# A change to a kernel

A Trainium2 kernel in Tile for eight cores. Each change is traced through the code before it is run; then its result is given, and at the end why.

## The inputs

From the reference program:

~~~python
D_MODEL = 1024
BATCH = 1
SEQ = 256
DEPTH = 2
CHUNK = 64
N_A = DEPTH // 2
N_B = DEPTH - N_A
N_DENSE = (DEPTH + 1) // 2
N_MOE = DEPTH // 2
GMLP_CHUNK = 128
A_FFN = 6 * D_MODEL
A_HALF = A_FFN // 2
A_GROUPS = 8
A_GROUP_DIM = A_HALF // A_GROUPS
B_HEAD_DIM = 64
B_HEADS = D_MODEL // B_HEAD_DIM
Q_BLOCK = 128
D_FF = ((8 * D_MODEL // 3 + 255) // 256) * 256
N_EXPERTS = 8
TOP_K = 2
D_EXPERT = 7 * D_MODEL // 2
RMS_EPS = 1e-6
NEG_INF = -1e30
kernel_name = "yoco_gmlp_fox_moe_trunk"
_drawn_inputs = setup_float32
def setup_float32(seed: int = 0) -> dict:
    key = jax.random.key(0)
    ks = jax.random.split(key, 24)
    def dense(k, shape, fan_in, s=1.0):
        return jax.random.normal(k, shape, jnp.float32) * (s * fan_in ** -0.5)
    def gain(k, shape):
        return 1.0 + 0.02 * jax.random.normal(k, shape, jnp.float32)
    return {
        "x": jax.random.normal(ks[0], (BATCH, SEQ, D_MODEL), jnp.float32),
        "a_norm_g": gain(ks[1], (N_A, D_MODEL)),
        "a_w_in": dense(ks[2], (N_A, D_MODEL, A_FFN), D_MODEL),
        "a_v_norm_g": gain(ks[3], (N_A, A_HALF)),
        "a_w_spatial": dense(ks[4], (N_A, A_GROUPS, GMLP_CHUNK, GMLP_CHUNK), GMLP_CHUNK, 0.5),
        "a_b_spatial": 1.0 + 0.1 * jax.random.normal(ks[5], (N_A, A_GROUPS, GMLP_CHUNK), jnp.float32),
        "a_w_out": dense(ks[6], (N_A, A_HALF, D_MODEL), A_HALF),
        "f_norm_g": gain(ks[7], (N_DENSE, D_MODEL)),
        "f_w_in": dense(ks[8], (N_DENSE, D_MODEL, 2 * D_FF), D_MODEL),
        "f_w_out": dense(ks[9], (N_DENSE, D_FF, D_MODEL), D_FF),
        "kv_norm_g": gain(ks[10], (D_MODEL,)),
        "kv_w": dense(ks[11], (D_MODEL, 2 * D_MODEL + B_HEADS), D_MODEL),
        "kv_b_f": 4.0 + 0.1 * jax.random.normal(ks[12], (B_HEADS,), jnp.float32),
        "k_norm_g": gain(ks[13], (B_HEAD_DIM,)),
        "b_norm_g": gain(ks[14], (N_B, D_MODEL)),
        "b_w_in": dense(ks[15], (N_B, D_MODEL, 2 * D_MODEL), D_MODEL),
        "q_norm_g": gain(ks[16], (N_B, B_HEAD_DIM)),
        "b_w_out": dense(ks[17], (N_B, D_MODEL, D_MODEL), D_MODEL),
        "m_norm_g": gain(ks[18], (N_MOE, D_MODEL)),
        "m_w_router": dense(ks[19], (N_MOE, D_MODEL, N_EXPERTS), D_MODEL),
        "m_w_in": dense(ks[20], (N_MOE, N_EXPERTS, D_MODEL, 2 * D_EXPERT), D_MODEL),
        "m_w_out": dense(ks[21], (N_MOE, N_EXPERTS, D_EXPERT, D_MODEL), D_EXPERT),
    }
def setup_float32(seed=0):
    import zlib
    import numpy as np
    out = dict(_drawn_inputs(seed))
    spreads = {}
    factors = {'a_v_norm_g': 3.438,
     'kv_norm_g': 8.0,
     'kv_b_f': 3.807,
     'k_norm_g': 5.066,
     'b_norm_g': 4.507,
     'q_norm_g': 8.0,
     'm_norm_g': 2.68}
    for name, (base, spread) in spreads.items():
        noise = np.random.default_rng([zlib.crc32(name.encode()), seed]).standard_normal(out[name].shape)
        drawn = base * np.exp(spread * noise) if base else spread * noise
        out[name] = __import__('jax').numpy.asarray(drawn.astype(out[name].dtype))
    for name, factor in factors.items():
        out[name] = (out[name] * factor).astype(out[name].dtype)
    return out
def setup_inputs():
    return {k: jnp.asarray(v).astype(jnp.bfloat16) for k, v in setup_float32(0).items()}
~~~

## The kernel

This version passes the check below.

~~~python
import numpy as np
import concourse.bass as bass
from concourse import mybir
F32 = mybir.dt.float32
BF = mybir.dt.bfloat16
F16 = mybir.dt.float16
AF = mybir.ActivationFunctionType
OP = mybir.AluOpType
AX = mybir.AxisListType
GROUPS = [list(range(8))]
EPS = 1e-6
NEG = -1e30
CAP = 96
def input_shard_spec():
    e = ("core_a", "core_b", "hbm")
    return {
        "a_v_norm_g": (None, e),
        "a_w_spatial": (None, e, None, None),
        "a_b_spatial": (None, e, None),
        "a_w_out": (None, e, None),
        "f_norm_g": (None, e),
        "f_w_out": (None, e, None),
        "kv_b_f": (e,),
        "b_w_out": (None, None, e),
        "m_norm_g": (None, e),
        "m_w_router": (None, e, None),
        "m_w_in": (None, e, None, None),
        "m_w_out": (None, e, None, None),
    }
def kernel(tc, ins, outs):
    nc = tc.nc
    V, S, G, PE, SP = nc.vector, nc.scalar, nc.gpsimd, nc.tensor, nc.sync
    pid = SP.partition_id()
    out = outs[0]
    from contextlib import ExitStack
    es = ExitStack()
    psum = es.enter_context(tc.psum_pool(name="psum", bufs=1))
    P0 = es.enter_context(tc.sbuf_pool(name="p0", bufs=1))
    PW = es.enter_context(tc.sbuf_pool(name="pw", bufs=1))
    def mm_ps(shape, dt=F32, tag="mm", bufs=4):
        return psum.tile(shape, dt, name="ps_" + tag, tag=tag, bufs=bufs)
    loads = []
    def load(dst, src, depth=3, q=None):
        i = (q or SP).dma_start(out=dst, in_=src)
        if depth is None:
            return i
        loads.append(i)
        if len(loads) > depth:
            tc.add_manual_dep(
                i.ins, loads[-1 - depth].ins.name,
                mybir.DependencyInfo(mybir.DependencyClass.Sync, mybir.DependencyReason.DATA),
                reason="bound the loads in flight",
            )
        return i
    def after(inst, anchor):
        tc.add_manual_dep(
            inst.ins, anchor.ins.name,
            mybir.DependencyInfo(mybir.DependencyClass.NoSync, mybir.DependencyReason.SCHED_ONLY),
            reason="order on the engine",
        )
        return inst
    ea = ExitStack()
    PK = ea.enter_context(tc.sbuf_pool(name="pk", bufs=1))
    eb = ExitStack()
    PA = eb.enter_context(tc.sbuf_pool(name="pa", bufs=1))
    S.preload_act_table_set("gelu_and_others")
    xtok = PA.tile([128, 2, 1024], BF, name="xtok", tag="snd1")
    x2 = ins["x"][0].rearrange("(c p) d -> p c d", p=128)
    wvs = [PW.tile([128, 4, 384], BF, name="wv%d" % i, tag="wi%s6" % "ab"[i]) for i in range(2)]
    wus = [PW.tile([128, 4, 384], BF, name="wu%d" % i, tag="wi%s7" % "ab"[i]) for i in range(2)]
    win = ins["a_w_in"][0].rearrange("(k p) n -> p k n", p=128)
    small = PA.tile([128, 8], BF, name="ga_bf")
    wsp = PA.tile([128, 128], BF, name="wsp")
    bsp = PA.tile([128, 128], BF, name="bsp")
    gvb = PA.tile([128, 3], BF, name="gvb")
    awo01 = PW.tile([128, 2, 1024], BF, name="awo01", tag="wod0")
    awo2 = PA.tile([128, 1, 1024], BF, name="awo2")
    awo = [awo01[:, 0, :], awo01[:, 1, :], awo2[:, 0, :]]
    awo_s = ins["a_w_out"][0].rearrange("(k p) n -> p k n", p=128)
    xown = PA.tile([128, 2, 128], BF, name="xown")
    gfb = PA.tile([128, 1], BF, name="gfb")
    gkv = PK.tile([128, 2, 8], BF, name="gkv")
    bfb = PK.tile([128, 2], BF, name="bfb")
    gkq = PK.tile([128, 2], BF, name="gkq")
    gmb = PK.tile([128, 1], BF, name="gmb")
    wrb = PK.tile([128, 8], BF, name="wrb")
    sel = P0.tile([128, 8], F32, name="sel")
    eye8 = nc.inline_tensor(np.eye(8, dtype=np.float32), name="eye8")
    load(xtok[:, 0, :], x2[:, 0, :], None)
    load(small[:], ins["a_norm_g"][0].rearrange("(k p) -> p k", p=128), None, nc.scalar)
    load(wvs[0][:], win[:, 0:4, bass.ds(pid * 384 + 3072, 384)], None)
    load(xtok[:, 1, :], x2[:, 1, :], None, nc.scalar)
    load(wvs[1][:], win[:, 4:8, bass.ds(pid * 384 + 3072, 384)], None)
    load(wus[0][:], win[:, 0:4, bass.ds(pid * 384, 384)], None)
    load(wus[1][:], win[:, 4:8, bass.ds(pid * 384, 384)], None)
    load(wsp[:], ins["a_w_spatial"][0, 0], None)
    load(gvb[:], ins["a_v_norm_g"][0].rearrange("(k p) -> p k", p=128), None)
    load(bsp[:], ins["a_b_spatial"][0, 0, :].partition_broadcast(128), None)
    load(xown[:], x2[:, :, bass.ds(pid * 128, 128)], None)
    for k in range(3):
        load(awo[k], awo_s[:, k, :])
    load(gfb[:], ins["f_norm_g"][0].unsqueeze(1), None)
    load(gkv[:, 0, :], ins["kv_norm_g"][:].rearrange("(k p) -> p k", p=128), None)
    load(gkv[:, 1, :], ins["b_norm_g"][0].rearrange("(k p) -> p k", p=128), None)
    kvraw = PA.tile([128, 8, 514], BF, name="kvraw")
    kv_s = ins["kv_w"][:, :].rearrange("(k p) n -> p k n", p=128)
    bq_s = ins["b_w_in"][0].rearrange("(k p) n -> p k n", p=128)
    load(kvraw[:, :, 0:128], kv_s[:, :, bass.ds(pid * 128, 128)])
    load(kvraw[:, :, 128:130], kv_s[:, :, bass.ds(pid * 2 + 2048, 2)])
    load(kvraw[:, :, 130:258], kv_s[:, :, bass.ds(pid * 128 + 1024, 128)])
    load(kvraw[:, :, 258:386], bq_s[:, :, bass.ds(pid * 128, 128)])
    load(kvraw[:, :, 386:514], bq_s[:, :, bass.ds(pid * 128 + 1024, 128)])
    fwi = PA.tile([128, 8, 704], BF, name="fwi")
    fwi_s = ins["f_w_in"][0].rearrange("(k p) n -> p k n", p=128)
    for k in range(0, 8, 4):
        load(fwi[:, k:k + 4, 0:352], fwi_s[:, k:k + 4, bass.ds(pid * 352, 352)])
        load(fwi[:, k:k + 4, 352:704], fwi_s[:, k:k + 4, bass.ds(pid * 352 + 2816, 352)])
        if k == 0:
            load(bfb[:], ins["kv_b_f"][:].partition_broadcast(128), None)
    for i in range(2):
        load(gkq[i * 64:i * 64 + 64, 0:1], ins["k_norm_g"][:].unsqueeze(1), None)
        load(gkq[i * 64:i * 64 + 64, 1:2], ins["q_norm_g"][0].unsqueeze(1), None)
    fwo_t = PA.tile([128, 3, 1024], BF, name="fwo")
    fwo = [fwo_t[:, k, :] for k in range(3)]
    KF = [(0, 128), (128, 128), (256, 96)]
    for k, (o, n) in enumerate(KF):
        load(fwo_t[:n, k, :], ins["f_w_out"][0, o:o + n, :])
    load(gmb[:], ins["m_norm_g"][0].unsqueeze(1), None)
    load(wrb[:], ins["m_w_router"][0], None)
    load(sel[:], eye8[bass.ds(pid, 1), :].flatten().partition_broadcast(128), None)
    wo = PK.tile([128, 8, 128], BF, name="wo")
    load(wo[:], ins["b_w_out"][0].rearrange("(k p) n -> p k n", p=128))
    NJ = 14
    wia = [None] * NJ
    wib = [None] * NJ
    mwi = ins["m_w_in"][0, 0].rearrange("(k p) n -> p k n", p=128)
    mwo = ins["m_w_out"][0, 0].rearrange("(k p) n -> p k n", p=128)
    wod = [None] * NJ
    def load_in(j, pool):
        wia[j] = pool.tile([128, 8, 256], BF, name="wia%d" % j, tag="wia%d" % j)
        wib[j] = pool.tile([128, 8, 256], BF, name="wib%d" % j, tag="wib%d" % j)
        for k in (0, 4):
            load(wia[j][:, k:k + 4, :], mwi[:, k:k + 4, j * 256:j * 256 + 256])
            load(wib[j][:, k:k + 4, :], mwi[:, k:k + 4, 3584 + j * 256:3584 + j * 256 + 256])
    def load_out(j, pool, tag=None):
        wod[j] = pool.tile([128, 2, 1024], BF, name="wod%d" % j, tag=tag or "wod%d" % j)
        for k in range(2):
            load(wod[j][:, k, :], mwo[:, 2 * j + k, :])
    NE, NO1 = 8, 1
    for j in range(6):
        load_in(j, PW)
    E = mybir.EngineType
    es.enter_context(tc.manual_schedule(engines={E.PE, E.Activation, E.DVE, E.Pool}))
    nsel = P0.tile([2, 2, 128], F16, name="nsel")
    mh = P0.tile([128, 4], F32, name="mh")
    G.memset(mh[:], -0.5)
    idf = P0.tile([128, 128], F32, name="idf")
    G.memset(idf[:], 0.0)
    G.affine_select(out=idf[:], in_=idf[:], compare_op=OP.not_equal, fill=1.0, base=0, pattern=[[-1, 128]], channel_multiplier=1)
    for i in range(2):
        G.tensor_scalar(nsel[:, i, :], idf[0:2, i:i + 1].to_broadcast([2, 128]), -1.0, None, op0=OP.mult)
    idb = P0.tile([128, 128], BF, name="idb")
    V.tensor_copy(idb[:], idf[:])
    idh = P0.tile([128, 128], F16, name="idh")
    V.tensor_copy(idh[:], idf[:])
    ones = P0.tile([128, 128], F32, name="ones")
    G.memset(ones[:], 1.0)
    tri = P0.tile([128, 128], F32, name="tri")
    G.memset(tri[:], 1.0)
    G.affine_select(out=tri[:], in_=tri[:], compare_op=OP.is_ge, fill=0.0, base=0, pattern=[[1, 128]], channel_multiplier=-1)
    stri = P0.tile([128, 128], F32, name="stri")
    G.memset(stri[:], 1.0)
    G.affine_select(out=stri[:], in_=stri[:], compare_op=OP.is_gt, fill=0.0, base=0, pattern=[[1, 128]], channel_multiplier=-1)
    cmask = P0.tile([128, 128], F32, name="cmask")
    G.memset(cmask[:], 0.0)
    G.affine_select(out=cmask[:], in_=cmask[:], compare_op=OP.is_ge, fill=NEG, base=0, pattern=[[-1, 128]], channel_multiplier=1)
    cmb = P0.tile([128, 128], BF, name="cmb")
    V.tensor_copy(cmb[:], cmask[:])
    iot = P0.tile([128, CAP], F32, name="iot")
    G.iota(iot[:], pattern=[[1, CAP]], base=0, channel_multiplier=0, allow_small_or_imprecise_dtypes=True)
    ga = PA.tile([128, 8], F32, name="ga")
    V.tensor_copy(ga[:], small[:])
    gv = PA.tile([128, 3], F32, name="gv")
    gf = PA.tile([128, 1], F32, name="gf")
    bB = PA.tile([128, 128], F32, name="bB")
    def rstd_of(ss, n, pool, nm):
        r = pool.tile([128, 1], F32, name=nm)
        V.tensor_scalar(r[:], ss, 1.0 / n, EPS, op0=OP.mult, op1=OP.add)
        G.tensor_tensor(r[:], r[:], mh[:, 0:1], op=OP.pow)
        return r
    def bcast_row(r, pool, nm):
        diag = pool.tile([128, 128], F32, name=nm + "_d", tag="diag")
        V.tensor_scalar(diag[:], idf[:], r[:], None, op0=OP.mult)
        ps = mm_ps([128, 128], tag="sm", bufs=2)
        PE.matmul(ps[:], lhsT=ones[:], rhs=diag[:], start=True, stop=True)
        R = pool.tile([128, 128], F32, name=nm, tag="R" + nm[-1])
        S.activation(R[:], ps[:], AF.Copy)
        return R
    class Block:
        def __init__(self, stream, outs):
            self.cm = tc.collective(replica_groups=GROUPS, shared_outs=outs, sems=len(outs), stream=stream)
            self.cc, self.outs, self.open = self.cm.__enter__(), outs, True
        def send(self, i, src, kind, pat):
            inc = self.cc.remote_dma_broadcast_einops(self.outs[i], src, remote_sem=self.cc.sems[i], **{kind: pat})
            self.cc.wait_inc(self.cc.sems[i], inc, acquire=[self.outs[i]])
            if self.open:
                self.cm.__exit__(None, None, None)
                self.open = False
    AG = "R p f -> S p R f"
    A2A = "R p S f -> S p R f"
    wT = PA.tile([128, 128], BF, name="wT")
    xhi = PK.tile([128, 8, 256], F16, name="xhi", tag="big0")
    xlo = PK.tile([128, 8, 256], F16, name="xlo", tag="big1")
    resid = PA.tile([128, 2, 128], F32, name="res0")
    rx = [None, None]
    def x_norm(c):
        scr = PA.tile([128, 1024], F32, name="scr", tag="snd0")
        ssx = PA.tile([128, 1], F32, name="ssx%d" % c)
        S.activation(scr[:], xtok[:, c, :], AF.Square, accum_out=ssx[:])
        rx[c] = rstd_of(ssx[:], 1024, PA, "rx%d" % c)
    def x_tr(c, q):
        sl = slice(c * 128, c * 128 + 128)
        pst = mm_ps([128, 4, 128], BF, tag="sm" if c else "tp", bufs=2)
        for i in range(4):
            k = q * 4 + i
            PE.transpose(pst[:, i, :], xtok[:, c, k * 128:k * 128 + 128], idb[:])
        for i in range(4):
            k = q * 4 + i
            S.activation(xhi[:, k, sl], pst[:, i, :], AF.Copy, scale=ga[:, k:k + 1])
        for i in range(4):
            k = q * 4 + i
            V.scalar_tensor_tensor(xlo[:, k, sl], pst[:, i, :], ga[:, k:k + 1], xhi[:, k, sl], op0=OP.mult, op1=OP.subtract)
    def own_and_w():
        pst = mm_ps([128, 3, 128], BF, tag="tp", bufs=2)
        PE.transpose(pst[:, 2, :], wsp[:], idb[:])
        for c in range(2):
            PE.transpose(pst[:, c, :], xown[:, c, :], idb[:])
        V.tensor_copy(resid[:], pst[:, 0:2, :])
        V.tensor_copy(wT[:], pst[:, 2, :])
        V.memset(wT[64:128, 0:64], 0.0)
    ssa = [PA.tile([128, 8, 1], F32, name="ssa%d" % c) for c in range(2)]
    vg, uu, pv, Rx = [None] * 2, [None] * 2, [None] * 2, [None] * 2
    def v_mm(c, ks):
        sl = slice(c * 128, c * 128 + 128)
        if ks[0] == 0:
            pv[c] = mm_ps([128, 384])
        for k in ks:
            PE.matmul(pv[c][:], lhsT=xhi[:, k, sl], rhs=wvs[k // 4][:, k % 4, :], start=(k == 0), stop=False)
            PE.matmul(pv[c][:], lhsT=xlo[:, k, sl], rhs=wvs[k // 4][:, k % 4, :], start=False, stop=(k == 7))
    def v_act(c):
        vg[c] = PA.tile([128, 384], F32, name="vg%d" % c, tag="vg%d" % c)
        S.activation(vg[c][:], pv[c][:], AF.Gelu, scale=rx[c][:])
        scr = PA.tile([128, 384], F32, name="scr2", tag="snd1")
        ssv = PA.tile([128, 1], F32, name="ssv%d" % c)
        V.scalar_tensor_tensor(scr[:], vg[c][:], 1.0, vg[c][:], op0=OP.mult, op1=OP.mult, accum_out=ssv[:])
        b1.send(c, ssv[:], "repeat", AG)
    def u_part(c, ms):
        sl = slice(c * 128, c * 128 + 128)
        if uu[c] is None:
            uu[c] = PA.tile([128, 3, 128], F32, name="uu%d" % c, tag="uu%d" % c)
        for m in ms:
            ps = mm_ps([128, 128])
            for k in range(8):
                PE.matmul(ps[:], lhsT=wus[k // 4][:, k % 4, m * 128:m * 128 + 128], rhs=xhi[:, k, sl], start=(k == 0), stop=False)
                PE.matmul(ps[:], lhsT=wus[k // 4][:, k % 4, m * 128:m * 128 + 128], rhs=xlo[:, k, sl], start=False, stop=(k == 7))
            up = PA.tile([128, 128], F32, name="up", tag="up", bufs=2)
            V.tensor_tensor(up[:], ps[:], Rx[c][:], op=OP.mult)
            S.activation(uu[c][:, m, :], up[:], AF.Gelu)
    snd = [None, None]
    rcv = [PA.tile([128, 8, 128], F32, name="rcv%d" % c) for c in range(2)]
    hTf = [PA.tile([128, 8, 129], F32, name="fT%d" % c) for c in range(2)]
    b1 = Block("b1", [ssa[0][:], ssa[1][:], rcv[0][:], rcv[1][:], hTf[0][:], hTf[1][:]])
    def out_partial(c, whi, wlo, wmat, kts, hook=None):
        n = len(kts)
        snd[c] = PA.tile([128, 8, 128], F32, name="snd%d" % c, tag="snd%d" % c)
        pss = [mm_ps([128, 2, 128]) for _ in range(4)]
        for ks in (range(n - 1), range(n - 1, n)):
            for hh in range(4):
                if hook is not None and ks[0] == n - 1 and hh in hook:
                    hook[hh]()
                for i in range(2):
                    d = hh * 2 + i
                    for k in ks:
                        kn = kts[k][1]
                        w = wmat[k][:kn, d * 128:d * 128 + 128]
                        PE.matmul(pss[hh][:, i, :], lhsT=w, rhs=whi[:kn, k, :], start=(k == 0 and i == 0), stop=False)
                        PE.matmul(pss[hh][:, i, :], lhsT=w, rhs=wlo[:kn, k, :], start=False, stop=(k == n - 1 and i == 1))
                if ks[0] == n - 1:
                    S.copy(snd[c][:, hh * 2:hh * 2 + 2, :], pss[hh][:])
    rv = [None, None]
    def v_norm(c, ssa):
        ssum = PA.tile([128, 1], F32, name="ssum%d" % c)
        V.tensor_reduce(ssum[:], ssa[:, :, 0], axis=AX.X, op=OP.add)
        rv[c] = rstd_of(ssum[:], 3072, PA, "rv%d" % c)
    def mid_v(c):
        vhi = PA.tile([128, 3, 128], F16, name="vhi%d" % c)
        vlo = PA.tile([128, 3, 128], F16, name="vlo%d" % c)
        ps = mm_ps([128, 3, 128])
        for m in range(3):
            vm = vg[c][:, m * 128:m * 128 + 128]
            S.activation(vhi[:, m, :], vm, AF.Copy, scale=rv[c][:])
            V.scalar_tensor_tensor(vlo[:, m, :], vm, rv[c][:], vhi[:, m, :], op0=OP.mult, op1=OP.subtract)
            PE.matmul(ps[:, m, :], lhsT=vhi[:, m, :], rhs=wT[:], start=True, stop=False)
            PE.matmul(ps[:, m, :], lhsT=vlo[:, m, :], rhs=wT[:], start=False, stop=True)
        return ps
    def mid_t(c, ps):
        thi = PA.tile([128, 3, 128], F16, name="thi%d" % c, tag="thi%d" % c)
        tlo = PA.tile([128, 3, 128], F16, name="tlo%d" % c, tag="tlo%d" % c)
        t2s = []
        for m in range(3):
            tt = PA.tile([128, 128], F32, name="tt", tag="tt", bufs=2)
            V.scalar_tensor_tensor(tt[:], ps[:, m, :], gv[:, m:m + 1], bB[:], op0=OP.mult, op1=OP.add)
            t2 = PA.tile([128, 128], F32, name="t2", tag="t2", bufs=3)
            V.tensor_tensor(t2[:], tt[:], uu[c][:, m, :], op=OP.mult)
            S.activation(thi[:, m, :], t2[:], AF.Copy)
            t2s.append(t2)
            if m:
                V.tensor_tensor(tlo[:, m - 1, :], t2s[m - 1][:], thi[:, m - 1, :], op=OP.subtract)
        V.tensor_tensor(tlo[:, 2, :], t2s[2][:], thi[:, 2, :], op=OP.subtract)
        return thi, tlo
    h = [[resid[:, c, :] for c in range(2)]]
    def send_partial(c, stage):
        blk, i = stage
        blk.send(i + c, snd[c][:], "rearrange", A2A)
    def reduce_scatter(c, nm, pool, lvl):
        red = PA.tile([128, 128], F32, name="red%d" % c)
        V.tensor_reduce(red[:], rcv[c][:].rearrange("p r t -> p t r"), axis=AX.X, op=OP.add)
        hn = pool.tile([128, 128], F32, name=nm + "%d" % c)
        V.tensor_tensor(hn[:], red[:], h[lvl][c], op=OP.add)
        if len(h) == lvl + 1:
            h.append([None, None])
        h[lvl + 1][c] = hn[:]
        return hn
    def share_a(c, hn, g, nm, pool):
        payf = pool.tile([128, 129], F32, name=nm + "p%d" % c)
        pay = payf[:].bitcast(F16)
        sq = pool.tile([128, 128], F32, name=nm + "q%d" % c)
        S.activation(sq[:], hn[:], AF.Square)
        if g is None:
            V.tensor_copy(pay[:, 0:128], hn[:])
            V.tensor_tensor(pay[:, 128:256], hn[:], pay[:, 0:128], op=OP.subtract)
        else:
            V.tensor_scalar(pay[:, 0:128], hn[:], g[:], None, op0=OP.mult)
            V.scalar_tensor_tensor(pay[:, 128:256], hn[:], g[:], pay[:, 0:128], op0=OP.mult, op1=OP.subtract)
        return payf, sq
    def share_b(c, payf, sq, nm, stage):
        ps = mm_ps([128, 1], tag="sm", bufs=2)
        PE.matmul(ps[:], lhsT=sq[:], rhs=ones[:, 0:1], start=True, stop=True)
        S.copy(payf[:, 128:129], ps[:])
        blk, i, dst = stage
        blk.send(i + c, payf[:], "repeat", AG)
        return dst[c][:].bitcast(F16), dst[c]
    def mean_sq(hT, pool, nm):
        ms = pool.tile([128, 1], F32, name=nm)
        V.tensor_reduce(ms[:], hT[:, :, 128], axis=AX.X, op=OP.add)
        return ms
    gkvf = PK.tile([128, 2, 8], F32, name="gkvf")
    gq = PK.tile([128, 1], F32, name="gq")
    gkqf = PK.tile([128, 2], F32, name="gkqf")
    bff = PK.tile([128, 2], F32, name="bff")
    gm = PK.tile([128, 1], F32, name="gm")
    wr = PK.tile([128, 8], F32, name="wr")
    w1 = PK.tile([128, 8, 514], F16, name="w1")
    w2 = PK.tile([128, 8, 258], F16, name="w2")
    def small_gains():
        V.tensor_copy(gkqf[:], gkq[:])
        V.scalar_tensor_tensor(gq[:], gkqf[:, 0:1], 0.125, gkqf[:, 1:2], op0=OP.mult, op1=OP.mult)
        V.tensor_copy(bff[:], bfb[:])
        V.tensor_copy(gm[:], gmb[:])
        V.tensor_copy(wr[:], wrb[:])
    def fold(ks):
        for k in ks:
            S.activation(w1[:, k, 0:258], kvraw[:, k, 0:258], AF.Copy, scale=gkvf[:, 0, k:k + 1])
            V.tensor_scalar(w1[:, k, 258:514], kvraw[:, k, 258:514], gkvf[:, 1, k:k + 1], None, op0=OP.mult)
            V.scalar_tensor_tensor(w2[:, k, 130:258], kvraw[:, k, 258:386], gkvf[:, 1, k:k + 1], w1[:, k, 258:386], op0=OP.mult, op1=OP.subtract)
            V.scalar_tensor_tensor(w2[:, k, 0:130], kvraw[:, k, 0:130], gkvf[:, 0, k:k + 1], w1[:, k, 0:130], op0=OP.mult, op1=OP.subtract)
    MF = [(0, 128), (128, 128), (256, 96)]
    fps = [[None] * 3, [None] * 3]
    Rf = [None, None]
    fhi, flo = [None, None], [None, None]
    rf = [None, None]
    def f_norm_a(c):
        rf[c] = rstd_of(mean_sq(hs[c], PA, "msf%d" % c)[:], 1024, PA, "rf%d" % c)
    def f_norm_b(c):
        Rf[c] = bcast_row(rf[c], PA, "Rf%d" % c)
    def f_mm(c, m, ys=(0, 1)):
        o, n = MF[m]
        if ys[0] == 0:
            fps[c][m] = mm_ps([128, 2, 128])
        for y in ys:
            for k in range(8):
                for z in range(2):
                    PE.matmul(fps[c][m][:n, y, :], lhsT=fwi[:, k, y * 352 + o:y * 352 + o + n], rhs=hT[c][:, k, z * 128:z * 128 + 128], start=(k == 0 and z == 0), stop=(k == 7 and z == 1))
    def f_gate(c, m, filler=None):
        o, n = MF[m]
        if m == 0:
            fhi[c] = PA.tile([128, 3, 128], F16, name="fhi%d" % c, tag="thi%d" % c)
            flo[c] = PA.tile([128, 3, 128], F16, name="flo%d" % c, tag="tlo%d" % c)
        ab = PA.tile([128, 2, 128], F32, name="fab", tag="vg%d" % (m % 2))
        V.tensor_tensor(ab[:n], fps[c][m][:n], Rf[c][:n].unsqueeze(1).to_broadcast([n, 2, 128]), op=OP.mult)
        sut = PA.tile([128, 3, 128], F32, name="sut", tag="uu%d" % (m % 2))
        s, u, t = sut[:, 0, :], sut[:, 1, :], sut[:, 2, :]
        S.activation(s[:n], ab[:n, 0, :], AF.Tanh, scale=0.5)
        V.scalar_tensor_tensor(u[:n], ab[:n, 0, :], 0.5, ab[:n, 1, :], op0=OP.mult, op1=OP.mult)
        V.scalar_tensor_tensor(t[:n], s[:n], 1.0, u[:n], op0=OP.add, op1=OP.mult)
        S.activation(fhi[c][:n, m, :], t[:n], AF.Copy)
        if filler is not None:
            filler()
        V.tensor_tensor(flo[c][:n, m, :], t[:n], fhi[c][:n, m, :], op=OP.subtract)
    KA = [(0, 128), (128, 128), (256, 128)]
    hT, hT2, hs, hs2 = [[None, None] for _ in range(4)]
    warm_n = [0]
    def warm(n):
        ps = mm_ps([128, 4, 128], tag="sm", bufs=2)
        for _ in range(n):
            PE.matmul(ps[:], lhsT=idb[:], rhs=idb[:].unsqueeze(1).to_broadcast([128, 4, 128]), start=True, stop=True)
    def finish_a(c, nm, pool, lvl, g, key):
        hn = reduce_scatter(c, nm, pool, lvl)
        return share_a(c, hn, g, key, pool)
    sh, pm = [None, None], [None, None]
    kTf, b2 = [], []
    def open_b2():
        kTf.extend(PK.tile([128, 8, 129], F32, name="kT%d" % c, tag="big%d" % c) for c in range(2))
        b2.append(Block("b2", [rcv[0][:], rcv[1][:], kTf[0][:], kTf[1][:]]))
    def set_pm(c):
        pm[c] = mid_v(c)
    def set_sh(c, *a):
        sh[c] = finish_a(c, *a)
    def set_hT(c):
        hT[c], hs[c] = share_b(c, sh[c][0], sh[c][1], "f", (b1, 4, hTf))
    def set_hT2(c):
        hT2[c], hs2[c] = share_b(c, sh[c][0], sh[c][1], "k", (b2[0], 2, kTf))
    x_tr(0, 0)
    x_norm(0)
    x_tr(0, 1)
    x_tr(1, 0)
    x_tr(1, 1)
    x_norm(1)
    v_mm(0, range(0, 8))
    v_mm(1, range(0, 8))
    Rx[0] = bcast_row(rx[0], PA, "Rx0")
    Rx[1] = bcast_row(rx[1], PA, "Rx1")
    v_act(0)
    u_part(0, [0])
    v_act(1)
    own_and_w()
    V.tensor_copy(gv[:], gvb[:])
    V.tensor_copy(bB[:], bsp[:])
    u_part(0, [1])
    u_part(0, [2])
    v_norm(0, ssa[0])
    set_pm(0)
    mt0 = mid_t(0, pm[0])
    u_part(1, [0])
    u_part(1, [1])
    v_norm(1, ssa[1])
    V.tensor_copy(gkvf[:], gkv[:])
    V.tensor_copy(gf[:], gfb[:])
    u_part(1, [2])
    out_partial(0, mt0[0], mt0[1], awo, KA, {1: lambda: set_pm(1)})
    send_partial(0, (b1, 2))
    mt1 = mid_t(1, pm[1])
    fold([0])
    out_partial(1, mt1[0], mt1[1], awo, KA, {0: lambda: set_sh(0, "h1", PA, 0, gf, "f"), 3: lambda: set_hT(0)})
    send_partial(1, (b1, 2))
    load_in(6, PW)
    load_in(7, PW)
    load_out(0, PW)
    warm(6)
    f_mm(0, 0)
    f_norm_a(0)
    set_sh(1, "h1", PA, 0, gf, "f")
    f_norm_b(0)
    f_mm(0, 1, (0,))
    set_hT(1)
    f_mm(0, 1, (1,))
    open_b2()
    f_gate(0, 0, lambda: fold([1]))
    small_gains()
    f_mm(0, 2)
    f_gate(0, 1, lambda: fold([2]))
    f_norm_a(1)
    fold([3])
    f_mm(1, 0)
    f_gate(0, 2)
    f_norm_b(1)
    out_partial(0, fhi[0], flo[0], fwo, KF)
    send_partial(0, (b2[0], 0))
    f_gate(1, 0, lambda: fold([4]))
    fold([5])
    f_mm(1, 1)
    f_mm(1, 2)
    f_gate(1, 1, lambda: fold([6]))
    f_gate(1, 2)
    S.preload_act_table_set("natural_log_exp_and_others")
    out_partial(1, fhi[1], flo[1], fwo, KF, {0: lambda: set_sh(0, "h2", PK, 1, None, "k"), 3: lambda: set_hT2(0)})
    send_partial(1, (b2[0], 0))
    fold([7])
    set_sh(1, "h2", PK, 1, None, "k")
    eb.close()
    el = ExitStack()
    PD = el.enter_context(tc.sbuf_pool(name="pd", bufs=1, reuse_waits="tile"))
    for j in range(NE, NJ):
        load_in(j, PD)
    NO = 8
    for j in range(NO1, NO):
        load_out(j, PD)
    kT = PK.tile([128, 256], F32, name="kT")
    qT = PK.tile([128, 256], F32, name="qT")
    cumh = PK.tile([2, 256], F16, name="cumh")
    cuml = PK.tile([2, 256], F16, name="cuml")
    vv = [None, None]
    nlf = [None, None]
    st, b3 = [dict(), dict()], []
    oT = [PK.tile([128, 8, 128], F16, name="oT%d" % c) for c in range(2)]
    xtf = [PK.tile([128, 8, 73], F32, name="xt%d" % c) for c in range(2)]
    xt = [t[:].bitcast(F16) for t in xtf]
    def b_r(c):
        msq = mean_sq(hs2[c], PK, "msq%d" % c)
        V.tensor_scalar(msq[:], msq[:], 1.0 / 1024, EPS, op0=OP.mult, op1=OP.add)
        r = PK.tile([128, 1], F32, name="rk%d" % c)
        G.tensor_tensor(r[:], msq[:], mh[:, 0:1], op=OP.pow)
        em = PK.tile([128, 1], F32, name="em%d" % c)
        V.tensor_scalar(em[:], msq[:], EPS, None, op0=OP.mult)
        nr = PK.tile([128, 1], F32, name="nr%d" % c)
        V.tensor_scalar(nr[:], r[:], -1.0, None, op0=OP.mult)
        st[c].update(r=r, em=em, nr=nr)
    def b_proj(c, hooks):
        hh = hT2[c]
        p1 = mm_ps([128, 258])
        p2 = mm_ps([128, 256])
        st[c].update(p1=p1, p2=p2)
        for k in range(8):
            if k in hooks:
                hooks[k]()
            hi, lo = hh[:, k, 0:128], hh[:, k, 128:256]
            PE.matmul(p1[:], lhsT=hi, rhs=w1[:, k, 0:258], start=(k == 0), stop=False)
            PE.matmul(p1[:, 0:130], lhsT=hi, rhs=w2[:, k, 0:130], start=False, stop=False)
            PE.matmul(p1[:, 0:130], lhsT=lo, rhs=w1[:, k, 0:130], start=False, stop=(k == 7))
        if 8 in hooks:
            hooks[8]()
        for k in range(8):
            hi, lo = hh[:, k, 0:128], hh[:, k, 128:256]
            PE.matmul(p2[:], lhsT=hi, rhs=w1[:, k, 258:514], start=(k == 0), stop=False)
            PE.matmul(p2[:, 0:128], lhsT=hi, rhs=w2[:, k, 130:258], start=False, stop=False)
            PE.matmul(p2[:, 0:128], lhsT=lo, rhs=w1[:, k, 258:386], start=False, stop=(k == 7))
    def b_norm(c):
        T0 = slice(c * 128, c * 128 + 128)
        p1, p2, r = st[c]["p1"], st[c]["p2"], st[c]["r"]
        ss = PK.tile([128, 4], F32, name="ss4", tag="ss4")
        scr = PK.tile([128, 4, 64], F32, name="scr", tag="scr3")
        f = PK.tile([128, 2], F32, name="fg", tag="fg")
        V.scalar_tensor_tensor(f[:], p1[:, 128:130], r[:], bff[:], op0=OP.mult, op1=OP.add)
        fa = PK.tile([128, 2], F32, name="fga", tag="fga")
        V.scalar_tensor_tensor(fa[:], f[:], -1.0, f[:], op0=OP.mult, op1=OP.max)
        for i in range(2):
            S.activation(scr[:, i, :], p1[:, i * 64:i * 64 + 64], AF.Square, accum_out=ss[:, i:i + 1])
        for i in range(2):
            S.activation(scr[:, 2 + i, :], p2[:, i * 64:i * 64 + 64], AF.Square, accum_out=ss[:, 2 + i:3 + i])
        xx = PK.tile([128, 4], F32, name="xx", tag="xx")
        V.tensor_scalar(xx[:], ss[:], 1.0 / 64, st[c]["em"][:], op0=OP.mult, op1=OP.add)
        y = PK.tile([128, 4], F32, name="y", tag="y")
        S.activation(fa[:], fa[:], AF.Exp, scale=-1.0)
        S.activation(y[:], xx[:], AF.Ln)
        S.activation(y[:], y[:], AF.Exp, scale=-0.5)
        S.activation(fa[:], fa[:], AF.Ln, bias=1.0)
        t = PK.tile([128, 4], F32, name="t", tag="t")
        V.tensor_tensor(t[:], y[:], y[:], op=OP.mult)
        V.scalar_tensor_tensor(t[:], t[:], -0.5, xx[:], op0=OP.mult, op1=OP.mult)
        V.scalar_tensor_tensor(y[:], t[:], 1.5, y[:], op0=OP.add, op1=OP.mult)
        st[c]["a"] = []
        for j, p in enumerate((p1, p2)):
            a = PK.tile([128, 128], F32, name="a%d" % j, tag="a%d" % j)
            V.tensor_tensor(a[:].rearrange("p (h d) -> p h d", h=2), p[:, 0:128].rearrange("p (h d) -> p h d", h=2), y[:, 2 * j:2 * j + 2].unsqueeze(2).to_broadcast([128, 2, 64]), op=OP.mult)
            st[c]["a"].append(a)
        nlf[c] = PK.tile([128, 2], F32, name="nlf%d" % c)
        V.scalar_tensor_tensor(nlf[c][:], f[:], 0.0, fa[:], op0=OP.min, op1=OP.subtract)
    def b_tr(c):
        T0 = slice(c * 128, c * 128 + 128)
        for a, dst in zip(st[c]["a"], (kT, qT)):
            pt = mm_ps([128, 128], tag="tp", bufs=2)
            PE.transpose(pt[:], a[:], idf[:])
            if dst is kT:
                S.copy(dst[:, T0], pt[:])
            else:
                V.tensor_scalar(dst[:, T0], pt[:], gq[:], None, op0=OP.mult)
        pc = mm_ps([2, 128], tag="sm", bufs=2)
        PE.matmul(pc[:], lhsT=nlf[c][:], rhs=tri[:], start=True, stop=(c == 0))
        if c == 1:
            PE.matmul(pc[:], lhsT=nlf[0][:], rhs=ones[:], start=False, stop=True)
        V.tensor_copy(cumh[:, T0], pc[:])
        V.tensor_tensor(cuml[:, T0], pc[:], cumh[:, T0], op=OP.subtract)
    def b_gate(c):
        vv[c] = PK.tile([128, 128], F16, name="vv%d" % c)
        S.activation(vv[c][:], st[c]["p1"][:, 130:258], AF.Copy, scale=st[c]["r"][:])
        sg = PK.tile([128, 128], F32, name="sg", tag="sg", bufs=2)
        S.activation(sg[:], st[c]["p2"][:, 128:256], AF.Exp, scale=st[c]["nr"][:])
        V.tensor_scalar(sg[:], sg[:], 1.0, None, op0=OP.add)
        V.reciprocal(sg[:], sg[:])
        st[c]["sg"] = sg
    def b_qk(c):
        T0 = slice(c * 128, c * 128 + 128)
        nk = (c + 1) * 128
        pls = [mm_ps([128, 256]) for i in range(2)]
        for i in range(2):
            PE.matmul(pls[i][:, 0:nk], lhsT=qT[i * 64:i * 64 + 64, T0], rhs=kT[i * 64:i * 64 + 64, 0:nk], start=True, stop=False)
            PE.matmul(pls[i][:, c * 128:nk], lhsT=idb[:], rhs=cmb[:], start=False, stop=False)
            PE.matmul(pls[i][:, 0:nk], lhsT=nsel[:, i, :], rhs=cumh[:, 0:nk], start=False, stop=False)
            PE.matmul(pls[i][:, 0:nk], lhsT=nsel[:, i, :], rhs=cuml[:, 0:nk], start=False, stop=True)
        st[c]["pls"] = pls
    def b_soft(c):
        nk, pls = (c + 1) * 128, st[c]["pls"]
        nm = PK.tile([128, 2], F32, name="nm", tag="nm")
        for i in range(2):
            V.tensor_reduce(nm[:, i:i + 1], pls[i][:, 0:nk], axis=AX.X, op=OP.max, negate=True)
        pr = PK.tile([128, 2, 256], F16, name="pr", tag="pr", bufs=2)
        sm = PK.tile([128, 2], F32, name="sm", tag="smx", bufs=2)
        for i in range(2):
            S.activation(pr[:, i, 0:nk], pls[i][:, 0:nk], AF.Exp, bias=nm[:, i:i + 1], accum_out=sm[:, i:i + 1])
        V.reciprocal(sm[:], sm[:])
        st[c].update(pr=pr, sm=sm)
    def b_pv(c):
        pr, sm, sg = st[c]["pr"], st[c]["sm"], st[c]["sg"]
        pT = PK.tile([128, 4, 128], F16, name="pT", tag="pT")
        pt = mm_ps([128, 4, 128], F16, tag="tp", bufs=2)
        po = mm_ps([128, 128], tag="sm", bufs=2)
        og = PK.tile([128, 128], F16, name="og", tag="og")
        for i in range(2):
            for b in range(c + 1):
                PE.transpose(pt[:, i * 2 + b, :], pr[:, i, b * 128:b * 128 + 128], idh[:])
            (S.copy if i else V.tensor_copy)(pT[:, i * 2:i * 2 + c + 1, :], pt[:, i * 2:i * 2 + c + 1, :])
        for i in range(2):
            for b in range(c + 1):
                PE.matmul(po[:, i * 64:i * 64 + 64], lhsT=pT[:, i * 2 + b, :], rhs=vv[b][:, i * 64:i * 64 + 64], start=(b == 0), stop=(b == c))
        for i in range(2):
            V.scalar_tensor_tensor(og[:, i * 64:i * 64 + 64], po[:, i * 64:i * 64 + 64], sm[:, i:i + 1], sg[:, i * 64:i * 64 + 64], op0=OP.mult, op1=OP.mult)
        pt = mm_ps([128, 128], F16, tag="tp", bufs=2)
        PE.transpose(pt[:], og[:], idh[:])
        pay = PK.tile([128, 128], F16, name="opay%d" % c)
        V.tensor_copy(pay[:], pt[:])
        b3[0].send(c, pay[:], "repeat", AG)
    h3t = P0.tile([128, 2, 128], F32, name="h3t")
    def B_out(c):
        ps = mm_ps([128, 128], tag="mm")
        for k in range(8):
            PE.matmul(ps[:], lhsT=wo[:, k, :], rhs=oT[c][:, k, :], start=(k == 0), stop=(k == 7))
        h3 = PK.tile([128, 128], F32, name="h3_%d" % c)
        V.tensor_tensor(h3[:], ps[:], h[2][c], op=OP.add)
        xg = PK.tile([128, 128], F32, name="xg%d" % c)
        S.activation(xg[:], h3[:], AF.Copy, scale=gm[:])
        sq = PK.tile([128, 128], F32, name="sq%d" % c)
        V.tensor_tensor(sq[:], h3[:], h3[:], op=OP.mult)
        pr = mm_ps([128, 16], tag="sm", bufs=2)
        PE.matmul(pr[:, 0:8], lhsT=xg[:], rhs=wr[:], start=True, stop=True)
        PE.matmul(pr[:, 8:9], lhsT=sq[:], rhs=ones[:, 0:1], start=True, stop=True)
        xpf = PK.tile([128, 73], F32, name="xp%d" % c)
        xp = xpf[:].bitcast(F16)
        V.tensor_copy(xpf[:, 64:73], pr[:, 0:9])
        pt = mm_ps([128, 128], tag="tp", bufs=2)
        PE.transpose(pt[:], xg[:], idf[:])
        S.copy(xp[:, 0:128], pt[:])
        b3[0].send(2 + c, xpf[:], "repeat", AG)
        pt = mm_ps([128, 128], tag="tp", bufs=2)
        PE.transpose(pt[:], h3[:], idf[:])
        V.tensor_copy(h3t[:, c, :], pt[:])
    def tr_qk(c):
        b_tr(c)
        b_qk(c)
    b_r(0)
    b_proj(0, {5: lambda: set_hT2(1)})
    b3.append(Block("b3", [oT[0][:], oT[1][:], xtf[0][:], xtf[1][:]]))
    b_norm(0)
    b_gate(0)
    b_r(1)
    b_proj(1, {8: lambda: tr_qk(0)})
    b_soft(0)
    b_norm(1)
    warm(6)
    b_tr(1)
    b_gate(1)
    b_qk(1)
    b_soft(1)
    b_pv(0)
    b_pv(1)
    S.preload_act_table_set("silu_and_others")
    B_out(0)
    warm(6)
    B_out(1)
    warm(8)
    msk = P0.tile([128, 2, 8], F32, name="msk")
    gat = P0.tile([128, 2, 8], F32, name="gat")
    r3 = [None, None]
    for c in range(2):
        lg9 = PK.tile([128, 9], F32, name="lg9_%d" % c)
        V.tensor_reduce(lg9[:], xtf[c][:, :, 64:73].rearrange("p r e -> p e r"), axis=AX.X, op=OP.add)
        r3[c] = rstd_of(lg9[:, 8:9], 1024, P0, "r3_%d" % c)
        top = PK.tile([128, 8], F32, name="top%d" % c)
        V.max(top[:], lg9[:, 0:8])
        V.tensor_scalar(msk[:, c, :], lg9[:, 0:8], top[:, 1:2], None, op0=OP.is_ge)
        mid = PK.tile([128, 1], F32, name="mid%d" % c)
        V.tensor_tensor(mid[:], top[:, 0:1], top[:, 1:2], op=OP.add)
        dd = PK.tile([128, 8], F32, name="dd%d" % c)
        V.tensor_scalar(dd[:], mid[:].to_broadcast([128, 8]), -0.5, None, op0=OP.mult)
        V.tensor_tensor(dd[:], dd[:], lg9[:, 0:8], op=OP.add)
        S.activation(dd[:], dd[:], AF.Tanh, scale=r3[c][:])
        V.tensor_scalar(dd[:], dd[:], 0.5, 0.5, op0=OP.mult, op1=OP.add)
        V.tensor_tensor(gat[:, c, :], dd[:], msk[:, c, :], op=OP.mult)
    pp = mm_ps([128, 2, 8], tag="sm", bufs=2)
    PE.matmul(pp[:, 0, :], lhsT=stri[:], rhs=msk[:, 0, :], start=True, stop=True)
    PE.matmul(pp[:, 1, :], lhsT=stri[:], rhs=msk[:, 1, :], start=True, stop=False)
    PE.matmul(pp[:, 1, :], lhsT=ones[:], rhs=msk[:, 0, :], start=False, stop=True)
    pos = P0.tile([128, 2, 8], F32, name="pos")
    V.tensor_copy(pos[:], pp[:])
    px = [None, None]
    for c in range(2):
        own_p = P0.tile([128, 2], F32, name="ownp%d" % c)
        scr = PK.tile([128, 8], F32, name="scr4", tag="scr4")
        V.scalar_tensor_tensor(scr[:], pos[:, c, :], 1.0, sel[:], op0=OP.mult, op1=OP.mult, accum_out=own_p[:, 0:1])
        V.scalar_tensor_tensor(scr[:], msk[:, c, :], r3[c][:], sel[:], op0=OP.mult, op1=OP.mult, accum_out=own_p[:, 1:2])
        px[c] = P0.tile([128, CAP], F16, name="px%d" % c)
        V.tensor_scalar(px[c][:], iot[:], own_p[:, 0:1], own_p[:, 1:2], op0=OP.is_equal, op1=OP.mult)
    xs = P0.tile([128, 8, CAP], BF, name="xs")
    for hh in range(2):
        ps = mm_ps([128, 4, CAP])
        for i in range(4):
            d = hh * 4 + i
            for c in range(2):
                PE.matmul(ps[:, i, :], lhsT=xt[c][:, d, 0:128], rhs=px[c][:], start=(c == 0), stop=(c == 1))
        (S.copy if hh else V.tensor_copy)(xs[:, hh * 4:hh * 4 + 4, :], ps[:])
    pgT = P0.tile([CAP, 8, 2, 128], F16, name="pgT")
    pgs = {}
    def combine_rows(e):
        pgs[e] = P0.tile([128, 2, CAP], F16, name="pg", tag="pg", bufs=2)
        for c in range(2):
            V.tensor_scalar(pgs[e][:, c, :], iot[:], pos[:, c, e:e + 1], gat[:, c, e:e + 1], op0=OP.is_equal, op1=OP.mult)
    def combine_matrix(e):
        pt = mm_ps([CAP, 2, 128], F16, tag="tp", bufs=2)
        for c in range(2):
            PE.transpose(pt[:, c, :], pgs[e][:, c, :], idh[:])
        S.copy(pgT[:, e, :, :], pt[:])
    py = [mm_ps([CAP, 512], tag="mm"), mm_ps([CAP, 512], tag="mm")]
    LATE = {8: (0, "wia0"), 9: (0, "wib0"), 10: (1, "wia1"), 11: (1, "wib1"), 12: (2, "wia2"), 13: (2, "wib2")}
    def up(j, e):
        ps = mm_ps([128, 2, CAP], tag="mm")
        for z, w in enumerate((wia[j], wib[j])):
            for k in range(8):
                PE.matmul(ps[:, z, :], lhsT=w[:, k, e * 128:e * 128 + 128], rhs=xs[:, k, :], start=(k == 0), stop=(k == 7))
        sl = P0.tile([128, CAP], F32, name="sl", tag="sl", bufs=2)
        S.activation(sl[:], ps[:, 0, :], AF.Silu)
        tb = P0.tile([128, CAP], BF, name="tb", tag="tb", bufs=3)
        V.tensor_tensor(tb[:], sl[:], ps[:, 1, :], op=OP.mult)
        return tb
    def down(j, e, tb):
        for n in range(2):
            PE.matmul(py[n][:], lhsT=tb[:], rhs=wod[j][:, e, n * 512:n * 512 + 512], start=(j == 0 and e == 0), stop=(j == NJ - 1 and e == 1))
    prev = None
    for j in range(NJ):
        for e in range(2):
            tb = up(j, e)
            if prev is not None:
                down(*prev)
            prev = (j, e, tb)
        if 2 <= j < 10:
            combine_rows(j - 2)
        if 3 <= j < 11:
            combine_matrix(j - 3)
        if j == 6:
            yr = PW.tile([CAP, 8, 128], BF, name="yr", tag="wib3")
            oall = PW.tile([128, 2, 8, 128], BF, name="oall", tag="wia4")
            b4 = Block("b4", [yr[:], oall[:]])
        for jj, (src, tag) in LATE.items():
            if src == j - 1:
                load_out(jj, PW, tag)
    down(*prev)
    yb = PW.tile([CAP, 1024], BF, name="yb", tag="wia3")
    S.copy(yb[:, 0:512], py[0][:])
    V.tensor_copy(yb[:, 512:1024], py[1][:])
    b4.send(0, yb[:].rearrange("p (r d) -> p r d", r=8), "rearrange", A2A)
    ob = P0.tile([128, 2, 128], BF, name="ob")
    ps = mm_ps([128, 2, 128])
    for c in range(2):
        for e in range(8):
            PE.matmul(ps[:, c, :], lhsT=pgT[:, e, c, :], rhs=yr[:, e, :], start=(e == 0), stop=(e == 7))
    V.tensor_tensor(ob[:], ps[:], h3t[:], op=OP.add)
    b4.send(1, ob[:], "repeat", "R p c d -> S p c R d")
    o2 = out[0].rearrange("(c p) d -> p c d", p=128)
    for c in range(2):
        (SP if c else nc.scalar).dma_start(out=o2[:, c, :], in_=oall[:, c].rearrange("p r d -> p (r d)"))
    el.close()
    ea.close()
    es.close()
~~~

## The check

Each version is built for the chip and then run in the instruction-level simulator with its race detector on. The run must end, and the outputs must be finite and agree with the reference within bounds. A version can fail by a data race, a semaphore race, a deadlock, NaN or inf, wrong values, a read of memory that it has not written, or a refusal by the build. The simulator fills memory that was never written with NaN and refuses most reads of bytes that still belong to an earlier tile. Tile gives a tile its slot at its first write; tiles of one tag take their slots in the order in which the code first writes them, while other ready work may be reordered; a deadlock over slots is found when the kernel is built.

## Change 1, to the kernel above

~~~diff
--- before.py
+++ after.py
@@ -128,7 +128,7 @@
     load(gmb[:], ins["m_norm_g"][0].unsqueeze(1), None)
     load(wrb[:], ins["m_w_router"][0], None)
     load(sel[:], eye8[bass.ds(pid, 1), :].flatten().partition_broadcast(128), None)
-    wo = PK.tile([128, 8, 128], BF, name="wo")
+    wo = PK.tile([128, 8, 128], BF, name="wo", tag="wo")
     load(wo[:], ins["b_w_out"][0].rearrange("(k p) n -> p k n", p=128))
     NJ = 14
     wia = [None] * NJ
@@ -360,8 +360,8 @@
     bff = PK.tile([128, 2], F32, name="bff")
     gm = PK.tile([128, 1], F32, name="gm")
     wr = PK.tile([128, 8], F32, name="wr")
-    w1 = PK.tile([128, 8, 514], F16, name="w1")
-    w2 = PK.tile([128, 8, 258], F16, name="w2")
+    w1 = PK.tile([128, 8, 514], F16, name="w1", tag="w1")
+    w2 = PK.tile([128, 8, 258], F16, name="w2", tag="w2")
     def small_gains():
         V.tensor_copy(gkqf[:], gkq[:])
         V.scalar_tensor_tensor(gq[:], gkqf[:, 0:1], 0.125, gkqf[:, 1:2], op0=OP.mult, op1=OP.mult)
@@ -711,14 +711,21 @@
     PE.matmul(pp[:, 1, :], lhsT=ones[:], rhs=msk[:, 0, :], start=False, stop=True)
     pos = P0.tile([128, 2, 8], F32, name="pos")
     V.tensor_copy(pos[:], pp[:])
-    px = [None, None]
+    px, own = [None, None], [None, None]
     for c in range(2):
-        own_p = P0.tile([128, 2], F32, name="ownp%d" % c)
+        own[c] = own_p = P0.tile([128, 2], F32, name="ownp%d" % c)
         scr = PK.tile([128, 8], F32, name="scr4", tag="scr4")
         V.scalar_tensor_tensor(scr[:], pos[:, c, :], 1.0, sel[:], op0=OP.mult, op1=OP.mult, accum_out=own_p[:, 0:1])
         V.scalar_tensor_tensor(scr[:], msk[:, c, :], r3[c][:], sel[:], op0=OP.mult, op1=OP.mult, accum_out=own_p[:, 1:2])
         px[c] = P0.tile([128, CAP], F16, name="px%d" % c)
         V.tensor_scalar(px[c][:], iot[:], own_p[:, 0:1], own_p[:, 1:2], op0=OP.is_equal, op1=OP.mult)
+    pc = mm_ps([128, 8], tag="sm", bufs=2)
+    for c in range(2):
+        PE.matmul(pc[:], lhsT=ones[:], rhs=msk[:, c, :], start=(c == 0), stop=(c == 1))
+    cntf = P0.tile([1, 1], F32, name="cntf")
+    V.tensor_reduce(cntf[:], pc[0:1, :], axis=AX.X, op=OP.max)
+    cnt = P0.tile([1, 1], mybir.dt.int32, name="cnt")
+    V.tensor_copy(cnt[:], cntf[:])
     xs = P0.tile([128, 8, CAP], BF, name="xs")
     for hh in range(2):
         ps = mm_ps([128, 4, CAP])
@@ -753,8 +760,63 @@
     def down(j, e, tb):
         for n in range(2):
             PE.matmul(py[n][:], lhsT=tb[:], rhs=wod[j][:, e, n * 512:n * 512 + 512], start=(j == 0 and e == 0), stop=(j == NJ - 1 and e == 1))
+    def slots_beyond(n):
+        px2 = [PK.tile([128, CAP], F16, name="px2_%d" % c, tag="px2_%d" % c) for c in range(2)]
+        for c in range(2):
+            V.tensor_scalar(own[c][:, 0:1], own[c][:, 0:1], -float(CAP), None, op0=OP.add)
+            V.tensor_scalar(pos[:, c, :], pos[:, c, :], -float(CAP), None, op0=OP.add)
+            V.tensor_scalar(px2[c][:], iot[:], own[c][:, 0:1], own[c][:, 1:2], op0=OP.is_equal, op1=OP.mult)
+        xs2 = PK.tile([128, 8, CAP], BF, name="xs2", tag="w2")
+        for d in range(8):
+            ps = mm_ps([128, CAP], tag="mm")
+            for c in range(2):
+                PE.matmul(ps[:], lhsT=xt[c][:, d, 0:128], rhs=px2[c][:], start=(c == 0), stop=(c == 1))
+            V.tensor_copy(xs2[:, d, :], ps[:])
+        py2 = [mm_ps([CAP, 512], tag="sm", bufs=2) for _ in range(2)]
+        for s in range(28):
+            o = s * 128
+            wab = PK.tile([128, 2, 8, 128], BF, name="wab", tag="big%d" % (s % 2))
+            wo2 = PK.tile([128, 1024], BF, name="wo2", tag=("wo", "w1")[s % 2])
+            SP.dma_start(out=wab[:, 0], in_=mwi[:, :, o:o + 128])
+            SP.dma_start(out=wab[:, 1], in_=mwi[:, :, 3584 + o:3584 + o + 128])
+            SP.dma_start(out=wo2[:], in_=mwo[:, s, :])
+            ps = mm_ps([128, 2, CAP], tag="mm")
+            for z in range(2):
+                for k in range(8):
+                    PE.matmul(ps[:, z, :], lhsT=wab[:, z, k, :], rhs=xs2[:, k, :], start=(k == 0), stop=(k == 7))
+            sl = P0.tile([128, CAP], F32, name="sl", tag="sl", bufs=2)
+            S.activation(sl[:], ps[:, 0, :], AF.Silu)
+            tb = P0.tile([128, CAP], BF, name="tb", tag="tb", bufs=3)
+            V.tensor_tensor(tb[:], sl[:], ps[:, 1, :], op=OP.mult)
+            for i in range(2):
+                PE.matmul(py2[i][:], lhsT=tb[:], rhs=wo2[:, i * 512:i * 512 + 512], start=(s == 0), stop=(s == 27))
+        yb2 = PK.tile([CAP, 1024], BF, name="yb2", tag="big0")
+        for i in range(2):
+            V.tensor_copy(yb2[:, i * 512:i * 512 + 512], py2[i][:])
+        yr2 = PK.tile([CAP, 8, 128], BF, name="yr2", tag="big1")
+        b5 = Block("b5", [yr2[:]])
+        b5.send(0, yb2[:].rearrange("p (r d) -> p r d", r=8), "rearrange", A2A)
+        po = mm_ps([128, 2, 128], tag="mm")
+        for e in range(8):
+            pg2 = PK.tile([128, 2, CAP], F16, name="pg2", tag="w2")
+            pgt2 = PK.tile([CAP, 2, 128], F16, name="pgt2", tag="wo")
+            pt = mm_ps([CAP, 2, 128], F16, tag="tp", bufs=2)
+            for c in range(2):
+                V.tensor_scalar(pg2[:, c, :], iot[:], pos[:, c, e:e + 1], gat[:, c, e:e + 1], op0=OP.is_equal, op1=OP.mult)
+                PE.transpose(pt[:, c, :], pg2[:, c, :], idh[:])
+            S.copy(pgt2[:], pt[:])
+            for c in range(2):
+                PE.matmul(po[:, c, :], lhsT=pgt2[:, c, :], rhs=yr2[:, e, :], start=(e == 0 and c == 0), stop=(e == 7 and c == 1))
+        V.tensor_tensor(h3t[:], h3t[:], po[:], op=OP.add)
+        if CAP * (n + 1) < 256:
+            with tc.If(many > CAP * (n + 1)):
+                slots_beyond(n + 1)
     prev = None
     for j in range(NJ):
+        if j == 10:
+            many = nc.values_load(cnt[:], min_val=0, max_val=256)
+            with tc.If(many > CAP):
+                slots_beyond(1)
         for e in range(2):
             tb = up(j, e)
             if prev is not None:
@@ -764,7 +826,7 @@
             combine_rows(j - 2)
         if 3 <= j < 11:
             combine_matrix(j - 3)
-        if j == 6:
+        if j == 10:
             yr = PW.tile([CAP, 8, 128], BF, name="yr", tag="wib3")
             oall = PW.tile([128, 2, 8, 128], BF, name="oall", tag="wia4")
             b4 = Block("b4", [yr[:], oall[:]])
~~~

### Trace

1. Hunks in order.
 - `wo`, `w1`, `w2`: explicit tags in PK, same shapes.
 - `own` keeps `own_p`. New `pc` [128,8] in PSUM tag "sm", `cntf` F32 [1,1] and `cnt` int32 [1,1] in P0.
 - `slots_beyond(n)`: new `px2` tiles; reused tags w2, big0, big1, wo, w1, sl, tb; PSUM tags mm, sm, tp; a collective `b5`; writes `own`, `pos`, `h3t`.
 - Loop head at j == 10: `nc.values_load`, then `tc.If(many > CAP)`.
 - `yr`, `oall`, `b4` are set up at j == 10 rather than 6.

2. Tag names. Does naming `wo`, `w1`, `w2` alter a slot? Each previously had its variable name as default tag, and the new tag is that same string. Later tiles under them: `wo2` 1024·2 = 2048 B against `wo` 8·128·2 = 2048 B and `w1` 8224 B; `xs2` 8·96·2 = 1536 B and `pg2` 384 B against `w2` 4128 B; `pgt2` 512 B in "wo". `wab` is 2·8·128·2 = 4096 B in big0/big1, whose maximum is `kTf` at 8·129·4 = 4128 B. No slot grows.

3. The count. `pc` gets ones·msk for c = 0 (start) and c = 1 (stop): every partition holds the per-expert totals of 256 tokens. Operands are F32, as for `pp`. `pp` and `pc` together use the two "sm" slots, and the earlier `pr` and `warm` tiles there have been finished with. `V.tensor_reduce(cntf[:], pc[0:1, :]...)` has one PSUM input, legal on VectorE. `cnt` is a small integer converted exactly, at most 256, which matches `max_val=256`. `cnt` is written before `values_load`, and Tile makes the semaphore.

4. Space, in bytes per partition.
 - PW: 16·4096 + 4096 = 69632.
 - PD: 6·8192 + 7·4096 = 77824. PA sums to about 77408 with 32 B padding, so PD sets the peak.
 - PK: big 8256, wo 2048, w1 8224, w2 4128, kT/qT 2048, cum 1024, oT 4096, xtf 4672, h2 group 3136, scr3/a/vv/sg/pr/pT/og/opay 7424, h3/xg/sq/xp 3712, small tiles about 1344: 50112.
 - P0: about 14272.
 - Sum 211840. Added: `px2` 2·192, `cntf` and `cnt` 32 each, 448 in all: 212288. The Trainium skill's SBUF page gives about 208 KiB usable. About 500 B remain. It fits, narrowly.

5. PSUM inside the branch. Banks: mm 4, sm 2, tp 2 = 8, unchanged. Two mm slots are held by `py` throughout. Can the branch run on two? Each `ps` is read by V or S before the tile after next is needed, and `po` is alone. `py2` takes both sm slots; nothing else in the branch asks for sm until they are copied to `yb2`. `pt` has tp. No cycle of slots.

6. `tb` with 3 slots. At j = 10 `prev` is (9, 1, tb), not consumed until after the branch. Would the third inner `tb` wait for that slot? Slots come from a free pool, and the kernel itself shows it: `py` holds two mm slots while `up` goes on taking others for 28 trips. So the inner tiles alternate over two free slots, with `sl` having both of its own.

7. Tags reused across the branch. big0/big1 last held `kTf`, read last in `b_proj`; w1 and w2 likewise; `wo` is last read in `B_out(1)`. All precede j = 10 on PE. In the branch: s = 0 uses big0/"wo", s = 1 big1/"w1", s = 14 big0/"wo", s = 26 big0/"wo", s = 27 big1/"w1". `yb2` in big0 follows s = 26, `yr2` in big1 follows s = 27, `pg2` in "w2" follows the last `xs2` read, `pgt2` in "wo" follows s = 26. Every reuse has an earlier reader to wait on and none waits on a later instruction.

8. Values altered under others. `pos` and `own` lose CAP in place. Does a later reader want the originals? `combine_rows(j - 2)` runs for j = 2 to 9, so e = 7 is built at j = 9; `combine_matrix(7)` at j = 10 reads `pgs`, not `pos`. `px` was built and consumed in `xs` earlier. `h3t` is read only at the end. Closed.

9. Accumulation. `po`: start only at e = 0, c = 0; the skill's PSUM page says that clears the bits of the whole bank, so e = 0, c = 1 overwrites and later trips add, on disjoint columns. `py2[i]` are separate banks. `py` groups stay open in their own banks and no start touches them.

10. Depth. n = 1: 192 < 256, a nested If at many > 192, which calls n = 2; 288 is not below 256, so it ends. `many` is bound before either call.

11. Do cores disagree about the branch, leaving a peer waiting in `b5`? `msk` comes from `xtf`, which each core broadcasts to all, reduced in the same order; the counts agree. On the given inputs the unchanged kernel drops tokens past 96 per expert and passes, which suggests that counts stay at or below 96 and the branch is not taken.

12. Move of `b4`. `yr` sits on wib3, last read at j = 3; `oall` on wia4, last read at j = 4; `yb` on wia3. Opening at the end of trip 10 precedes `b4.send(0, ...)` after the loop, so the wait has its setup. LATE loads are written at j = 1 to 3, before the branch in the code, and wait on `up` for j = 0 to 2.

13. SP in the branch. Loads for j = 10 to 13 are coded earlier. `SP.dma_start` for `wab` and `wo2` waits on slots freed by PE inside the branch.

14. What the lines do not show: whether a collective may be opened within `tc.If`, or the stream name "b5" opened twice. The Trainium skill does not say, so no fault is claimed.

15. Weighing. No printed line gives a cycle, an unwritten read, or a wrong value. The riskiest new access is the in-place shift of `pos`, closed by `if 2 <= j < 10:`; the narrowest margin is space, at about 500 B. The remaining risk is a builder refusal of the conditional collective. The forecast is a pass.

Verdict before the run: it passes the check (chance of passing: 72 in 100).

### Result

The version deadlocked.

~~~text
concourse.bass_interp.DeadlockException: Deadlock detected!
Tile ps_mm_2303 (needed by I-2293, BassTileConditionalBlock from kernel.py::818) is waiting for a slot of tag 'mm' of pool 'psum' (bufs=4); only 2 of that tag's slots are held (by ps_mm_1749, ps_mm_1750), but this control-flow block can't start until as many are free as its body uses.
If the tiles on a line above must be live at the same time, raise bufs= for their tag or give some of them another tag.
Core 0, ins I-4131, InstMatmult from kernel.py::754 deadlocked waiting for instruction I-2293, BassTileConditionalBlock from kernel.py::818 to start in instruction I-4131
Core 0, ins I-4131, InstMatmult from kernel.py::754 deadlocked waiting for instruction I-4057, InstMatmult from kernel.py::809 to start in instruction I-4131
Core 0, ins I-4131, InstMatmult from kernel.py::754 deadlocked waiting for instruction I-3139, InstMatmult from kernel.py::809 to start in instruction I-4131
Core 0, ins I-4132, InstMatmult from kernel.py::754 deadlocked waiting for instruction I-4131, InstMatmult from kernel.py::754 to start in instruction I-4132
Core 0, ins I-4133, InstMatmult from kernel.py::754 deadlocked waiting for instruction I-4132, InstMatmult from kernel.py::754 to start in instruction I-4133
Core 0, ins I-4134, InstMatmult from kernel.py::754 deadlocked waiting for instruction I-4133, InstMatmult from /op
~~~

## Trying a fix

The `tc.If` at line 818 needs all the `mm` slots its body uses free before it starts. `ps_mm_1749` and `ps_mm_1750`, likely `py`, hold two of four until after the loop, so at most two are free. The body asks for 8 `ps`, 28 `ps` and `po` per depth under `mm`, likely spread over all four. PE's line 754 matmul in `up` waits behind the block. Change 1's `mm` tags set this off; step 5 judged tile by tile. A repair must ask only for tags wholly free at entry. Tag `tp` is: its two slots are empty after `combine_matrix(6)`, whereas `py2` needs both `sm` slots. The same slip sits in `tb`: `prev` holds one of three, so the body's `tb` moves to dead PK tags `a0` and `a1`.

~~~diff
--- before.py
+++ after.py
@@ -769,5 +769,5 @@
         xs2 = PK.tile([128, 8, CAP], BF, name="xs2", tag="w2")
         for d in range(8):
-            ps = mm_ps([128, CAP], tag="mm")
+            ps = mm_ps([128, CAP], tag="tp", bufs=2)
             for c in range(2):
                 PE.matmul(ps[:], lhsT=xt[c][:, d, 0:128], rhs=px2[c][:], start=(c == 0), stop=(c == 1))
@@ -781,5 +781,5 @@
             SP.dma_start(out=wab[:, 1], in_=mwi[:, :, 3584 + o:3584 + o + 128])
             SP.dma_start(out=wo2[:], in_=mwo[:, s, :])
-            ps = mm_ps([128, 2, CAP], tag="mm")
+            ps = mm_ps([128, 2, CAP], tag="tp", bufs=2)
             for z in range(2):
                 for k in range(8):
@@ -787,5 +787,5 @@
             sl = P0.tile([128, CAP], F32, name="sl", tag="sl", bufs=2)
             S.activation(sl[:], ps[:, 0, :], AF.Silu)
-            tb = P0.tile([128, CAP], BF, name="tb", tag="tb", bufs=3)
+            tb = PK.tile([128, CAP], BF, name="tb", tag="a%d" % (s % 2))
             V.tensor_tensor(tb[:], sl[:], ps[:, 1, :], op=OP.mult)
             for i in range(2):
@@ -797,5 +797,5 @@
         b5 = Block("b5", [yr2[:]])
         b5.send(0, yb2[:].rearrange("p (r d) -> p r d", r=8), "rearrange", A2A)
-        po = mm_ps([128, 2, 128], tag="mm")
+        po = mm_ps([128, 2, 128], tag="tp", bufs=2)
         for e in range(8):
             pg2 = PK.tile([128, 2, CAP], F16, name="pg2", tag="w2")
~~~

The block no longer asks for `mm` or the old `tb` tag; `tp`, `sm` and `sl` are free at both depths when an arm starts. `po` holds one `tp` slot while each `pt` takes the other and is freed by `S.copy`, so no cycle arises. PSUM stays at eight banks, and 192 bytes of `tb` fit in the 512 of `a0` and `a1`. The main risk is a fault hidden so far, in the nested conditional collective or its reused buffers. Chance of passing: 70 in 100.

The patched version passed the check.

The pass confirms that the cycle on `mm` is cured, with both depths of the branch ordered; the patched version was not run on a chip. Moving `tb` was not tested alone, so its need is unproven; the message named only `mm`. How the body spreads over four slots stays a guess. The plan was stricter than the rule in saying that a repair must ask only for tags wholly free at entry: a tag that is partly held will do if its free slots are as many as the body uses. The change's purpose is kept.

## Why change 1 failed

The rule that decides the case comes from the message: a control-flow block "can't start until as many are free as its body uses". It is a demand of the whole body, made at entry, and it differs from tiles taking slots one at a time. Slots that only work coded after the block will free can never meet it where, as in this kernel, `tc.manual_schedule` keeps that work behind the block. Before the change the kernel had no `If`, so the slots that `py` keeps through the loop only narrowed what `up` rotated over.

On a chip. The build stops while the instructions are being ordered, so no program exists and nothing reaches a chip.

The trace in hindsight. Step 5 went wrong: "Can the branch run on two? Each `ps` is read by V or S before the tile after next is needed". It treated the branch as straight-line code. Step 6 reasoned the same way for "tb", arguing from `up`, which stands outside any control-flow block; no run shows whether that tag alone would have stopped the build. Step 15's "No printed line gives a cycle" rests on step 5 and is false with it.

The printed code showed that `py` spans the branch, that `prev` carries a `tb` into it, and that the body takes many tiles of both tags. Scheduling an `If` as one discrete unit should have prompted comparing the body's whole demand with the slots free at entry. The patched version passes that comparison for "tp", because nothing of that tag is live across the branch.

The block is scheduled whether or not it is taken, so the counts in step 11 have no bearing on this deadlock. If the branch is not taken on these inputs, as that step suggests, the pass does not test the values that a taken branch would compute.

To carry over. When a change adds an `If`, in a loop or outside one, compare for each tag the slots its whole body uses with those free at entry: tiles live across the block that its body does not use (accumulators, a carried `prev`) are subtracted, because the block needs its slots free before it starts.
